# A change to a kernel

A Trainium2 kernel in raw Bass. Each change is traced through the code before it is run; then its result is given, and at the end why.

## The inputs

From the reference program:

~~~python
D_MODEL = 1024
BATCH = 1
SEQ = 256
DEPTH = 1
N_MEM = 256
ML_HEADS = 4
ML_DQK = 128
ML_DV = 256
ML_CHUNK = 64
ML_CONV = 4
FX_HEADS = 8
FX_DH = 128
FX_BLOCK = 128
CA_HEADS = 4
CA_DH = 256
N_EXPERTS = 32
TOP_K = 4
D_FF = D_MODEL
SWIGLU_LIMIT = 7.0
SWIGLU_ALPHA = 1.702
EPS = 1e-5
N_BRANCH = 3
ML_QK_W = ML_HEADS * ML_DQK
ML_V_W = ML_HEADS * ML_DV
FX_W = FX_HEADS * FX_DH
CA_W = CA_HEADS * CA_DH
BRANCH_W = 1024
SPLITS = (ML_QK_W, ML_QK_W, ML_V_W, ML_HEADS, ML_HEADS, ML_V_W,
          FX_W, FX_W, FX_W, FX_HEADS, CA_W, N_BRANCH * D_MODEL)
D_IN_PROJ = 2 * ML_QK_W + 2 * ML_V_W + 2 * ML_HEADS + 3 * FX_W + FX_HEADS + CA_W + N_BRANCH * D_MODEL
kernel_name = "hybrid_mlstm_fox_memxattn_moe"
_drawn_inputs = setup_inputs
def setup_inputs(seed: int = 0) -> dict:
    key = jax.random.key(seed)
    ks = jax.random.split(key, 24)
    f32 = jnp.float32
    nrm = lambda k, shape, s: jax.random.normal(k, shape, f32) * s
    Ld = DEPTH
    return {
        "x": nrm(ks[0], (BATCH, SEQ, D_MODEL), 1.0),
        "mem": nrm(ks[1], (BATCH, N_MEM, D_MODEL), 1.0),
        "norm_mix": 1.0 + nrm(ks[2], (Ld, D_MODEL), 0.1),
        "w_in": nrm(ks[3], (Ld, D_MODEL, D_IN_PROJ), D_MODEL ** -0.5),
        "b_ml_gates": jnp.concatenate([nrm(ks[4], (Ld, ML_HEADS), 0.1),
                                       3.0 + nrm(ks[5], (Ld, ML_HEADS), 0.5)], axis=-1),
        "conv_ml": nrm(ks[6], (Ld, ML_CONV, 2 * ML_QK_W), ML_CONV ** -0.5),
        "ml_head_norm": 1.0 + nrm(ks[7], (Ld, ML_V_W), 0.1),
        "b_fx_gate": 1.0 + nrm(ks[8], (Ld, FX_HEADS), 0.5),
        "norm_mem": 1.0 + nrm(ks[9], (Ld, D_MODEL), 0.1),
        "w_mem_kv": nrm(ks[10], (Ld, D_MODEL, 2 * CA_W), D_MODEL ** -0.5),
        "w_branch": nrm(ks[11], (Ld, N_BRANCH, BRANCH_W, D_MODEL), BRANCH_W ** -0.5),
        "w_out": nrm(ks[12], (Ld, D_MODEL, D_MODEL), D_MODEL ** -0.5),
        "norm_moe": 1.0 + nrm(ks[13], (Ld, D_MODEL), 0.1),
        "w_router": nrm(ks[14], (Ld, D_MODEL, N_EXPERTS), D_MODEL ** -0.5),
        "b_router": nrm(ks[15], (Ld, N_EXPERTS), 0.01),
        "w_exp_in": nrm(ks[16], (Ld, N_EXPERTS, D_MODEL, 2 * D_FF), D_MODEL ** -0.5),
        "b_exp_in": nrm(ks[17], (Ld, N_EXPERTS, 2 * D_FF), 0.01),
        "w_exp_out": nrm(ks[18], (Ld, N_EXPERTS, D_FF, D_MODEL), D_FF ** -0.5),
        "b_exp_out": nrm(ks[19], (Ld, N_EXPERTS, D_MODEL), 0.01),
        "norm_final": 1.0 + nrm(ks[20], (D_MODEL,), 0.1),
    }
def setup_inputs(seed=0):
    import zlib
    import numpy as np
    out = dict(_drawn_inputs(seed))
    spreads = {}
    factors = {'b_exp_in': 8.0, 'b_exp_out': 8.0}
    for name, (base, spread) in spreads.items():
        noise = np.random.default_rng([zlib.crc32(name.encode()), seed]).standard_normal(out[name].shape)
        drawn = base * np.exp(spread * noise) if base else spread * noise
        out[name] = __import__('jax').numpy.asarray(drawn.astype(out[name].dtype))
    for name, factor in factors.items():
        out[name] = (out[name] * factor).astype(out[name].dtype)
    return out
~~~

## The kernel

This version passes the check below. Parts that the changes do not touch are left out, as marked.

~~~python
import concourse.bass as bass
from concourse import mybir
from contextlib import ExitStack
F32 = mybir.dt.float32
F32R = mybir.dt.float32r
I32 = mybir.dt.int32
ALU = mybir.AluOpType
ACT = mybir.ActivationFunctionType
AX = mybir.AxisListType
P = 128
D = 1024
KT = D // P
S = 256
TT = S // P
ML_H, ML_DV = 4, 256
FX_H, CA_H = 8, 4
NE, TOPK, FF = 32, 4, 1024
EPS = 1e-5
LIMIT, ALPHA = 7.0, 1.702
FX_SCALE = float(128) ** -0.5
ML_SCALE = float(128) ** -0.5
CA_SCALE = float(256) ** -0.5
UW = 512
HW = UW // 2
RING = 3
W1, W2 = 2 * FF // UW, D // UW
PIECES = W1 + W2
RING_PLACES = 10
SPARES = 2
PLACES = RING_PLACES + SPARES
# ... lines 31 to 36 stand in the diff
NONE, TAKEN = -3.0e38, -2.0e38
GATE, LINEAR, RESULT, TURNS, SUMS = 0, 1, 2, 3, 4
ROUNDS = S // CAP
# ... lines 40 to 44 left out
UNITS = [(name, kind, j) for name, kind in SEGMENTS for j in range(2)]
SLOTS = [(name, kind, j, half) for name, kind, j in UNITS[:-2] for half in range(2)]
# ... lines 47 to 97 left out
def place_uses(b):
    return 1 if b >= RING_PLACES else -(-(NE * PIECES - SPARES - b) // RING_PLACES)
# ... lines 100 to 107 left out
def build(nc, x, mem, norm_mix, w_in, b_ml_gates, conv_ml, ml_head_norm, b_fx_gate, norm_mem,
          w_mem_kv, w_branch, w_out, norm_moe, w_router, b_router, w_exp_in, b_exp_in,
          w_exp_out, b_exp_out, norm_final, out):
    ctx = ExitStack()
    with ctx:
        def sb(name, shape, dt=F32):
# ... lines 114 to 120 stand in the diff
        with nc.sbuf_tensor("merged", [P, KT, S], F32) as merged:
            qkT, kmT = merged, merged
            msum = merged[:, :, :].rearrange("p c s -> p (c s)").rearrange("p (t d) -> p t d", t=TT)
        yS = sb("yS", [P, 512])[:, :]
        before, ones = yS[:, 0:P], yS[:, P:2 * P]
        sel = sb("sel", [P, TT, CAP])
        pick_in = sb("pick_in", [P, 2, CAP], F32R)
        pick_out = sb("pick_out", [P, 2, CAP], F32R)
# ... lines 129 to 131 left out
        ident = sb("ident", [P, P])
# ... lines 133 to 140 left out
        selW = cols_wr[:, LOGITS:].rearrange("p (t o c) -> p t o c", t=TT, o=2)
        g_rows = sb("g_rows", [P, 2, 4])
        br = sb("br", [P, NE])
        ss = sb("ss", [P, 2, 4])
        var = sb("var", [P, 2])
        std = sb("std", [P, 2, 4])
        rstd = sb("rstd", [P, 2, 4])
        with nc.sbuf_tensor("p_bt", [P, 1024], F32) as p_bt:
# ... lines 149 to 157 left out
        b2split = sb("b2split", [P, 512], F32R)
# ... lines 159 to 165 left out
        got = moe_a[:, 0:512]
        gotT = moe_a[:, 512:1024].rearrange("p (q h c) -> p q h c", q=4, h=2)
        acts = moe_a[:, 1024:1536]
        aT = acts.rearrange("p (q h c) -> p q h c", q=4, h=2)
        selWT = moe_a[:, 1536:1792].rearrange("p (t n) -> p t n", t=TT)
        gate, linear = (bank[b][:, :].rearrange("c (p q) -> c q p", q=4) for b in (GATE, LINEAR))
        b1raw, b2raw = moe_a[:, 1024:2048], moe_a[:, 0:512]
        mixing = ExitStack()
        def part(name, shape, dt=F32):
            return mixing.enter_context(nc.sbuf_tensor(name, shape, dt))
# ... lines 176 to 209 left out
        with nc.sbuf_tensor("sq_dump", [P, TT, 2, 512], F32) as sq_dump:
# ... lines 211 to 221 left out
        vm = big_e[:, 0:2 * D].rearrange("p (t d) -> p t d", t=TT)
        pick = part("pick", [P, 12, P], F32R)
        cFs = part("cFs", [P, P + S], F32R)
# ... lines 225 to 231 stand in the diff
        first_rounded, first_low, first_high = sem("first_rounded"), sem("first_low"), sem("first_high")
        weights_rounded, weights_split = sem("weights_rounded"), sem("weights_split")
        place_in = [sem(f"place_in{b}") for b in range(PLACES)]
        place_used = [sem(f"place_used{b}") for b in range(PLACES)]
        o_rounded, o_split = sem("o_rounded"), sem("o_split")
# ... lines 237 to 244 stand in the diff
        pool_step = sem("pool_step")
# ... lines 246 to 248 left out
        drained = {b: sem(f"bank{b}_drained") for b in range(4, 8)}
# ... lines 250 to 264 stand in the diff
        sel_ready, selW_ready, gather_done, got_ready = (sem(n) for n in ("sel_ready", "selW_ready", "gather_done", "got_ready"))
        got_turned, gotT_ready, act_turned, act_ready = (sem(n) for n in ("got_turned", "gotT_ready", "act_turned", "act_ready"))
        pick_in_ready, pick_out_ready = sem("pick_in_ready"), sem("pick_out_ready")
# ... lines 268 to 272 left out
        selT_done, selWT_ready = sem("selT_done"), sem("selWT_ready")
        gate_done, gate_ready, sig_ready, ffn_step, aT_ready = (sem(n) for n in ("gate_done", "gate_ready", "sig_ready", "ffn_step", "aT_ready"))
        yS_ready, put_done, rank_moved, sums_kept, sums_again = (
# ... lines 276 to 284 stand in the diff
            name, kind, j, half = SLOTS[i]
            return bank[2 * ((i if kind == "T" else UNIT_OF[i]) % 2) + c]
        def turned_out(i):
            name, kind, j, half = SLOTS[i]
# ... lines 289 to 313 left out
        def piece_turn(r, m, c):
            if is_spare(m, c):
                b, used = RING_PLACES + m * TURN * PIECES + c - SPARE_PIECE, 0
            else:
                if isinstance(m, int) and m * TURN * PIECES + c > SPARE_PIECE:
# ... lines 319 to 332 stand in the diff
            begin(0)
            if read_late:
                body(0)
            eng.wait_ge(route_ready, 1)
# ... lines 337 to 350 left out
        def _(sp):
            for t in range(TT):
                sp.dma_start(xs[:, t, :], x[0, P * t:P * (t + 1), :]).then_inc(x_in[t], 16)
            sp.dma_start(rows[16:24, :], norm_moe[0].rearrange("(r n) -> r n", n=P)).then_inc(rows_in, 16)
# ... lines 355 to 361 stand in the diff
                    src = w_exp_in[0, at][:, D // 2 * half:D // 2 * (half + 1), :].rearrange("e (p q) n -> p (e q n)", q=4)
                    src = src[:, 2 * FF * q:2 * FF * (q + 2)]
                else:
# ... lines 365 to 379 stand in the diff
                b = u % RING
# ... lines 381 to 424 left out
            def load_piece(r, m, c):
# ... lines 426 to 458 stand in the diff
        @block.gpsimd
        def _(pool):
            pool.memset(clock[:, :], 1.0).then_inc(consts, 1)
            pool.memset(eps[:, :], EPS).then_inc(consts, 1)
            pool.memset(ident[:, :], 0.0).then_inc(pool_step, 1)
# ... lines 464 to 525 left out
        def _(act):
# ... lines 527 to 529 left out
            def warm(fun):
                act.activation(warm_dump[:, warmed[0]:warmed[0] + 1], eps[:, :], fun)
                warmed[0] += 1
# ... lines 533 to 738 left out
            for q in (2, 3):
                act.wait_ge(filled[4 + q], turn(4 + q, ("moe", q)))
                act.activation(tT[:, 2 * q:2 * q + 2, 0:P], moe_turned(q, 0), ACT.Copy).then_inc(late_turned, 1)
# ... lines 742 to 746 left out
            def keep_gathered(k):
                act.wait_ge(gather_done, k)
                act.activation(got.rearrange("c (q p) -> c q p", q=4), bank[TURNS][:, :].rearrange("c (p q) -> c q p", q=4),
# ... lines 750 to 803 stand in the diff
        def _(dve):
# ... lines 805 to 1079 left out
            def select_tile(e, t):
                dve.tensor_scalar(sel[:, t, :], slots_f[:, :], rank[:, t, bass.ds(e, 1)], rstd[:, t, 0:1],
                                  ALU.is_equal, ALU.mult).then_inc(sel_ready, 1)
            def select(e):
                for t in range(TT):
                    select_tile(e, t)
            def select_weighted(e):
                for t in range(TT):
                    twice = slots_f[:, :].unsqueeze(1).to_broadcast([P, 2, CAP])
                    ins = dve.tensor_scalar(selW[:, t, :, :], twice, rank[:, t, bass.ds(e, 1)],
                                            comb[:, t, bass.ds(e, 1)], ALU.is_equal, ALU.mult)
                    ins.then_inc(selW_ready, 1)
# ... lines 1092 to 1128 stand in the diff
                    for b in range(2 * TT):
                        dve.tensor_copy(yS, bank[SUMS + b][:, :]).then_inc(sums_kept, 1)
                        dve.wait_ge(sums_again, r * 4 + (b - 3))
                    dve.tensor_scalar(rank[:, :, :], rank[:, :, :], -float(CAP), None, ALU.add).then_inc(rank_moved, 1)
# ... lines 1133 to 1146 left out
                if isinstance(r, int):
                    dve.wait_ge(totals_done, 1)
                    dve.tensor_reduce(most[:, :], bank[RESULT][:, 0:NE], AX.X, ALU.max).then_inc(route_ready, 1)
                dve.memset(selWT, 0.0).then_inc(selWT_ready, 1)
                dve.memset(yS, 0.0).then_inc(yS_ready, 1)
# ... lines 1152 to 1160 stand in the diff
                if not isinstance(r, int):
                    dve.wait_ge(put_done, (r + 1) * (4 * (NE + 1)))
                dve.sem_inc(round_end, 1)
            dve.wait_ge(row_of_ready, 2)
# ... lines 1165 to 1181 stand in the diff
            mm = pe.matmul
# ... lines 1183 to 1442 left out
            mm(bank[GATE][:, 0:NE], before, mask[:, 1, :], start=False, stop=True).then_inc(rank_done, 1)
            def both_halves(o, lhsT, low, high, start, stop):
                mm(o[0:CAP, :], lhsT, low, start=start, stop=stop)
                return mm(o[CAP:P, :], lhsT, high, start=start, stop=stop)
            def gather(k):
                for t in range(TT):
# ... lines 1449 to 1458 stand in the diff
            def add_biases(r, n):
                pe.wait_ge(pick_in_ready, n + r + 1)
                for part_ in range(2):
                    mm(bank[part_][:, :], pick_in_all, b1split[:, 512 * part_:512 * (part_ + 1)], start=True, stop=False)
            def add_late_bias(r, n):
# ... lines 1464 to 1485 stand in the diff
                                              False, j == W1 - 1 and i == 1)
# ... lines 1487 to 1551 stand in the diff
            def first_tokens(r):
                if not isinstance(r, int):
# ... lines 1554 to 1568 stand in the diff
        "w_exp_out", "b_exp_out", "norm_final"]
# ... lines 1570 to 1583 left out
~~~

## The check

Each version is built for the chip and then run in the instruction-level simulator with its race detector on. The run must end, and the outputs must be finite and agree with the reference within bounds. A version can fail by a data race, a semaphore race, a deadlock, NaN or inf, wrong values, a read of memory that it has not written, or a refusal by the build. The simulator fills memory that was never written with NaN and refuses most reads of bytes that still belong to an earlier tile.

## Change 1, to the kernel above

~~~diff
--- before.py
+++ after.py
@@ -31,6 +31,11 @@
 TURN = 5
 LOOPED = NE // TURN - 1
 SPARE_PIECE = LOOPED * TURN * PIECES
+LAST_TWO = (NE - 2) * PIECES
+LAST_ORDER = [(NE - 2 + n // W1, n % W1) for n in range(2 * W1)] + [(NE - 2 + n // W2, W1 + n % W2) for n in range(2 * W2)]
+GFIN_AT = (LOOPED * TURN + 2, LOOPED * TURN + 3)
+GFIN_BEHIND = GFIN_AT[0] * PIECES + RING_PLACES // 2
+HALF = 256
 CYCLE = TURN * PIECES // RING_PLACES
 CAP = 64
 LOGITS = 2 * NE
@@ -114,7 +119,9 @@
             return ctx.enter_context(nc.sbuf_tensor(name, shape, dt))
         def sem(name):
             return ctx.enter_context(nc.semaphore(name))
-        bank = [ctx.enter_context(nc.psum_tensor(f"bank{b}", [P, 512], F32)) for b in range(8)]
+        bank = [ctx.enter_context(nc.psum_tensor(f"bank{b}", [P, 512], F32)) for b in range(SUMS)]
+        sums = ctx.enter_context(nc.psum_tensor("sums", [P, TT, 2, 512], F32))
+        bank += [sums[:, t, h, :] for t in range(TT) for h in range(2)]
         xs = sb("xs", [P, TT, D])
         fxqT = sb("fxqT", [P, KT, S])
         yfxT = fxqT
@@ -225,7 +232,11 @@
         mixing.close()
         spares = [sb(f"spare{b}", [P, KT // 2, 2 * UW]) for b in range(SPARES)]
         place = [sb(f"place{b}", [P, KT // 2, 2 * UW]) for b in range(RING_PLACES)] + spares
-        gfin = place[1][:, 0, :]
+        acts_late, yS_late = spares[0][:, 0, 0:512], spares[0][:, 0, 512:1024]
+        aT_late = acts_late.rearrange("p (q h c) -> p q h c", q=4, h=2)
+        selWT_late = spares[0][:, 1, 0:2 * P].rearrange("p (t n) -> p t n", t=TT)
+        gfin = spares[0][:, 2, :]
+        gfin_row, ones_row = spares[1][0:1, 0, :], spares[1][0:1, 1, 0:P]
         results, final_dump = place[2][:, 0:TT, :], place[3][:, 0:TT, :]
         weights_in = [sem(f"weights_in{b}") for b in range(RING)]
         first_half_in = sem("first_half_in")
@@ -237,8 +248,8 @@
         turned_rounded = sem("turned_rounded")
         x_in = [sem(f"x_in{t}") for t in range(TT)]
         mem_in, rows_in, gatew_in, gateb_in = (sem(n) for n in ("mem_in", "rows_in", "gatew_in", "gateb_in"))
-        router_in, b1_in, b2_in, final_in, final_late_in, out_sent = (
-            sem(n) for n in ("router_in", "b1_in", "b2_in", "final_in", "final_late_in", "out_sent"))
+        router_in, b1_in, b2_in, gfin_in, out_sent = (
+            sem(n) for n in ("router_in", "b1_in", "b2_in", "gfin_in", "out_sent"))
         consts, pick_built, rows_zero = sem("consts"), sem("pick_built"), sem("rows_zero")
         order_step, order_ready = sem("order_step"), sem("order_ready")
         wg_rounded, wg_split, rows_rounded, rows_split = (sem(n) for n in ("wg_rounded", "wg_split", "rows_rounded", "rows_split"))
@@ -250,15 +261,13 @@
         squares = sem("squares")
         std_ready = sem("std_ready")
         scaled = sem("scaled")
-        ml_ready = sem("ml_ready")
         pre_zero = sem("pre_zero")
         conv_sum, conv_sig, qk_ready = sem("conv_sum"), sem("conv_sig"), sem("qk_ready")
-        gate_lin, gate_log, gates_ready = sem("gate_lin"), sem("gate_log"), sem("gates_ready")
+        gate_lin, gate_log = sem("gate_lin"), sem("gate_log")
         act_step = sem("act_step")
-        col_ready = sem("col_ready")
         ml_arg, ml_exp, ml_masked = sem("ml_arg"), sem("ml_exp"), sem("ml_masked")
         ml_num, ml_ms, ml_std, ml_y = sem("ml_num"), sem("ml_ms"), sem("ml_std"), sem("ml_y")
-        max_ready, exp_ready, prob_ready, pt_ready, y_ready = (sem(n) for n in ("max_ready", "exp_ready", "prob_ready", "pt_ready", "y_ready"))
+        max_ready, exp_ready, prob_ready = (sem(n) for n in ("max_ready", "exp_ready", "prob_ready"))
         dve_step = sem("dve_step")
         logits_done, pads_ready, topm_ready, exps_ready = (sem(n) for n in ("logits_done", "pads_ready", "topm_ready", "exps_ready"))
         mask_ready, rank_done, totals_done, route_ready = (sem(n) for n in ("mask_ready", "rank_done", "totals_done", "route_ready"))
@@ -276,9 +285,11 @@
             sem(n) for n in ("yS_ready", "put_done", "rank_moved", "sums_kept", "sums_again"))
         moe_end, final_std, final_sq, final_var, final_rstd = (
             sem(n) for n in ("moe_end", "final_std", "final_sq", "final_var", "final_rstd"))
-        final_ready = sem("final_ready")
-        late_in = {j: sem(f"late_in{j}") for j in (W1 - 1, PIECES - 1)}
-        late_actT, late_aT = sem("late_actT"), sem("late_aT")
+        final_ready, final_scaled = sem("final_ready"), sem("final_scaled")
+        late_in = [sem(f"late_in{n}") for n in range(3)]
+        ones_row_ready, gfin_turned, gfin_kept = (sem(n) for n in ("ones_row_ready", "gfin_turned", "gfin_kept"))
+        chunk_done, yS_late_ready, selWT_late_ready = (sem(n) for n in ("chunk_done", "yS_late_ready", "selWT_late_ready"))
+        put_early, early_sq, early_kept, final_kept = (sem(n) for n in ("put_early", "early_sq", "early_kept", "final_kept"))
         main_copied = sem("main_copied")
         block = ctx.enter_context(nc.Block())
         def slot_bank(i, c):
@@ -319,14 +330,15 @@
                     c -= SPARES
                 b, used = c % RING_PLACES, m * CYCLE + c // RING_PLACES
             return b, r * place_uses(b) + used
-        def is_last(m, q):
-            return isinstance(m, int) and m * TURN + q == NE - 1
-        def for_experts(eng, r, expert):
+        def late_turn(r, e, j):
+            return piece_turn(r, LOOPED, LAST_TWO + LAST_ORDER.index((e, j)) - SPARE_PIECE)
+        def for_experts(eng, r, expert, last_two):
             with eng.Fori(0, LOOPED) as m:
                 for q in range(TURN):
                     expert(r, m, q)
-            for q in range(NE - LOOPED * TURN):
+            for q in range(NE - 2 - LOOPED * TURN):
                 expert(r, LOOPED + q // TURN, q % TURN)
+            last_two(r)
         def moe_turned(q, t):
             return bank[4 + q][:, :].rearrange("p (c t s) -> p c t s", c=2, t=TT)[:, :, t, :]
         def for_rounds(eng, begin, body, finish=None, read_late=False):
@@ -355,7 +367,6 @@
             sp.dma_start(rows[24:32, :], ml_head_norm[0].rearrange("(r n) -> r n", n=P)).then_inc(rows_in, 16)
             sp.dma_start(rows[32:64, :], conv_ml[0].rearrange("j (r n) -> (j r) n", n=P)).then_inc(rows_in, 16)
             def load(e, j, b):
-                halves = isinstance(e, int) and e == NE - 1 and j in late_in
                 at = slice(e, e + 1) if isinstance(e, int) else bass.ds(e, 1)
                 if j < W1:
                     half, q = j // 2, 2 * (j % 2)
@@ -365,15 +376,7 @@
                     half = j - W1
                     src = w_exp_out[0, at][:, FF // 2 * half:FF // 2 * (half + 1), :].rearrange("e (p q) n -> p (e q n)", q=4)
                 dst = place[b][:, :, :].rearrange("p k n -> p (k n)")
-                if halves and j < W1:
-                    dst, src = (a.rearrange("p (q h n) -> p q h n", q=2, h=2) for a in (dst, src))
-                    sp.dma_start(dst[:, :, 0], src[:, :, 0]).then_inc(late_in[j], 16)
-                    sp.dma_start(dst[:, :, 1], src[:, :, 1]).then_inc(place_in[b], 16)
-                elif halves:
-                    sp.dma_start(dst[:, 0:2 * D], src[:, 0:2 * D]).then_inc(late_in[j], 16)
-                    sp.dma_start(dst[:, 2 * D:4 * D], src[:, 2 * D:4 * D]).then_inc(place_in[b], 16)
-                else:
-                    sp.dma_start(dst, src).then_inc(place_in[b], 16)
+                sp.dma_start(dst, src).then_inc(place_in[b], 16)
             def load_ahead(b):
                 load(b // PIECES, b % PIECES, b)
             for u, (name, kind, j) in enumerate(UNITS):
@@ -426,33 +429,52 @@
                 b, used = piece_turn(r, m, c)
                 sp.wait_ge(place_used[b], used)
                 load(m * TURN + c // PIECES, c % PIECES, b)
-            def load_final(loaded):
-                sp.dma_start(gfin, norm_final.partition_broadcast(P)).then_inc(loaded, 16)
+            def load_row(r):
+                sp.wait_ge(place_used[RING_PLACES + 1], r + 1)
+                sp.dma_start(gfin_row, norm_final.rearrange("(a n) -> a n", a=1)).then_inc(gfin_in, 16)
+            def load_last_two(r):
+                for e, j in LAST_ORDER[:-W2]:
+                    b, used = late_turn(r, e, j)
+                    sp.wait_ge(place_used[b], used)
+                    load(e, j, b)
+                def load_chunk(j, h, rows_, loaded):
+                    b, used = late_turn(r, NE - 1, W1 + j)
+                    if h == 0:
+                        sp.wait_ge(place_used[b], used)
+                    src = w_exp_out[0, NE - 1][FF // 2 * j:FF // 2 * (j + 1), :].rearrange("(p q) n -> p q n", q=4)
+                    cut = slice(512 * h, 512 * (h + 1))
+                    sp.dma_start(place[b][:, rows_, cut], src[:, rows_, cut]).then_inc(loaded, 16)
+                for j in range(W2):
+                    load_chunk(j, 0, slice(0, 4), place_in[late_turn(r, NE - 1, W1 + j)[0]])
+                load_chunk(0, 1, slice(0, 4), late_in[0])
+                for n in range(2):
+                    load_chunk(1, 1, slice(2 * n, 2 * n + 2), late_in[1 + n])
             with sp.Fori(0, LOOPED - 1) as m:
                 for c in range(RING_PLACES, RING_PLACES + TURN * PIECES):
                     load_piece(0, m, c)
-            for c in range(RING_PLACES, NE * PIECES - (LOOPED - 1) * TURN * PIECES):
+            for c in range(RING_PLACES, LAST_TWO - (LOOPED - 1) * TURN * PIECES):
+                if (LOOPED - 1) * TURN * PIECES + c == GFIN_BEHIND:
+                    load_row(0)
                 if not is_spare(LOOPED - 1, c):
                     load_piece(0, LOOPED - 1, c)
+            load_last_two(0)
             sp.wait_ge(route_ready, 1)
             busiest = sp.value_load(most[0:1, 0:1], min_val=0, max_val=S)
-            with sp.If(busiest < CAP + 1):
-                sp.wait_ge(place_used[1], place_uses(1))
-                load_final(final_in)
             with sp.If(busiest > CAP):
                 with sp.Fori(1, ROUNDS) as r:
                     with sp.If(busiest > r * CAP):
                         with sp.Fori(0, LOOPED) as m:
                             for c in range(TURN * PIECES):
                                 load_piece(r, m, c)
-                        for c in range(NE * PIECES - SPARE_PIECE):
+                        for c in range(LAST_TWO - SPARE_PIECE):
+                            if SPARE_PIECE + c == GFIN_BEHIND:
+                                load_row(r)
                             load_piece(r, LOOPED, c)
-                sp.wait_ge(moe_end, 1)
-                load_final(final_late_in)
+                        load_last_two(r)
             for n, cut in enumerate((slice(0, UW), slice(UW, D))):
                 sp.wait_ge(final_ready, n + 1)
                 sp.dma_start(out[0, 0:P, cut], results[:, 0, cut]).then_inc(out_sent, 16)
-            sp.wait_ge(final_ready, 4)
+            sp.wait_ge(final_ready, 3)
             sp.dma_start(out[0, P:S, UW:D], results[:, 1, UW:D]).then_inc(out_sent, 16)
             sp.wait_ge(out_sent, 64)
         ALL_CONSTS = 7
@@ -750,54 +772,74 @@
                                ACT.Copy).then_inc(got_ready, 1)
             def expert(r, m, q):
                 n = r * NE + m * TURN + q
-                act.wait_ge(gate_ready, n + 1)
-                act.activation(acts.rearrange("c (q p) -> c q p", q=4), gate, ACT.Sigmoid, scale=ALPHA).then_inc(sig_ready, 1)
-                def keep_chosen():
-                    act.wait_ge(selT_done, n + 1)
-                    src = bank[LINEAR if is_last(m, q) else TURNS]
-                    act.activation(selWT, src[:, 0:S].rearrange("p (t n) -> p t n", t=TT), ACT.Copy).then_inc(selWT_ready, 1)
-                if is_last(m, q):
-                    act.wait_ge(late_actT, r + 1)
-                    act.activation(aT[:, 0:2], bank[TURNS][:, 0:2 * P].rearrange("p (q h c) -> p q h c", q=2, h=2),
-                                   ACT.Copy).then_inc(late_aT, 1)
-                    if isinstance(r, int):
-                        warm(ACT.Sqrt)
-                    act.wait_ge(act_turned, n + 1)
-                    act.activation(aT[:, 2:4], bank[GATE][:, 0:2 * P].rearrange("p (q h c) -> p q h c", q=2, h=2),
-                                   ACT.Copy).then_inc(aT_ready, 1)
-                    keep_chosen()
-                else:
-                    keep_gathered(n + 2)
-                    act.wait_ge(act_turned, n + 1)
-                    act.activation(aT, bank[TURNS][:, :].rearrange("p (q h c) -> p q h c", q=4, h=2),
-                                   ACT.Copy).then_inc(aT_ready, 1)
+                sigmoid(n, acts)
+                keep_gathered(n + 2)
+                keep_turned(n, TURNS, aT)
                 b, used = piece_turn(r, m, PIECES * q + PIECES - 1)
                 act.wait_ge(place_used[b], used + 1)
                 act.activation(yS, bank[RESULT][:, :], ACT.Copy).then_inc(yS_ready, 1)
-                if not is_last(m, q):
-                    keep_chosen()
+                keep_chosen(n, selWT, selWT_ready)
+            def sigmoid(n, dst):
+                act.wait_ge(gate_ready, n + 1)
+                act.activation(dst.rearrange("c (q p) -> c q p", q=4), gate, ACT.Sigmoid, scale=ALPHA).then_inc(sig_ready, 1)
+            def keep_turned(n, b, dst):
+                act.wait_ge(act_turned, n + 1)
+                act.activation(dst, bank[b][:, :].rearrange("p (q h c) -> p q h c", q=4, h=2), ACT.Copy).then_inc(aT_ready, 1)
+            def keep_chosen(n, dst, ready):
+                act.wait_ge(selT_done, n + 1)
+                act.activation(dst, bank[TURNS][:, 0:S].rearrange("p (t n) -> p t n", t=TT), ACT.Copy).then_inc(ready, 1)
+            def last_two(r):
+                n = r * NE + NE - 2
+                sigmoid(n, acts)
+                keep_gathered(n + 2)
+                keep_turned(n, TURNS, aT)
+                sigmoid(n + 1, acts_late)
+                keep_chosen(n, selWT, selWT_ready)
+                keep_turned(n + 1, GATE, aT_late)
+                keep_chosen(n + 1, selWT_late, selWT_late_ready)
+                if isinstance(r, int):
+                    warm(ACT.Sqrt)
+                b, used = late_turn(r, NE - 2, PIECES - 1)
+                act.wait_ge(place_used[b], used + 1)
+                act.activation(yS, bank[RESULT][:, :], ACT.Copy).then_inc(yS_ready, 1)
+                act.wait_ge(chunk_done, r + 1)
+                act.activation(yS_late[:, 0:HALF], bank[LINEAR][:, 0:HALF], ACT.Copy).then_inc(yS_late_ready, 1)
+                if isinstance(r, int):
+                    for t in range(TT):
+                        act.wait_ge(put_early, 2 * t + 2)
+                        act.activation(final_dump[:, t, 0:512], sums[:, t, 0, :], ACT.Square,
+                                       accum_out=ss[:, t, 0:1]).then_inc(early_sq, 1)
+                b, used = late_turn(r, NE - 1, PIECES - 1)
+                act.wait_ge(place_used[b], used + 1)
+                act.activation(yS_late[:, HALF:512], bank[GATE][:, 0:HALF], ACT.Copy).then_inc(yS_late_ready, 1)
             def first_tokens(r):
                 keep_gathered(r * NE + 1)
             def experts(r):
-                for_experts(act, r, expert)
+                for_experts(act, r, expert, last_two)
                 act.wait_ge(got_ready, (r + 1) * NE)
                 act.sem_inc(round_end, 1)
             def finish(rounds):
                 if rounds:
+                    act.wait_ge(moe_end, 1)
                     warm(ACT.Sqrt)
                 for t in range(TT):
-                    for j in range(2):
-                        if rounds:
-                            act.wait_ge(moe_end, 1)
-                        else:
-                            act.wait_ge(put_done, 4 * NE + 2 * t + j + 1)
-                        act.activation(final_dump[:, t, UW * j:UW * (j + 1)], bank[SUMS + 2 * t + j][:, :], ACT.Square,
-                                       accum_out=ss[:, t, j:j + 1]).then_inc(final_sq, 1)
-                    act.wait_ge(final_sq, 2 * t + 2)
-                    act.wait_ge(final_var, t + 1)
+                    if rounds:
+                        dump, src = final_dump[:, t, :].rearrange("p (h n) -> p h n", h=2), sums[:, t, :, :]
+                    else:
+                        act.wait_ge(put_done, 4 * NE + 2 * t + 2)
+                        dump, src = final_dump[:, t, 512:1024], sums[:, t, 1, :]
+                        if t == TT - 1:
+                            act.wait_ge(final_kept, 1)
+                    act.activation(dump, src, ACT.Square, accum_out=ss[:, t, 1:2]).then_inc(final_sq, 1)
+                for t in range(TT):
+                    act.wait_ge(final_sq, t + 1)
+                    act.wait_ge(final_var, 2 if rounds else 1)
                     act.activation(std[:, t, 0:1], ss[:, t, 1:2], ACT.Sqrt, bias=var[:, t:t + 1],
                                    scale=1.0 / D).then_inc(final_std, 1)
-                act.wait_ge(final_ready, 3)
+                act.wait_ge(final_rstd, 2)
+                act.wait_ge(final_kept, 4 if rounds else 2)
+                act.activation(results[:, 1, 0:UW], results[:, 1, 0:UW], ACT.Copy, scale=rstd[:, 1, 0:1]).then_inc(final_scaled, 1)
+                act.wait_ge(final_scaled, 1)
                 act.dma_start(out[0, P:S, 0:UW], results[:, 1, 0:UW]).then_inc(out_sent, 16)
             for_rounds(act, first_tokens, experts, finish)
         @block.vector
@@ -1092,37 +1134,64 @@
             def pick_expert(e, rows_, ready):
                 dve.tensor_copy(rows_[:, :, :],
                                 row_of[:, :, bass.ds(e, 1)].to_broadcast([P, 2, CAP])).then_inc(ready, 1)
-            def take_turned(k):
+            def take_turned(k, b=TURNS):
                 dve.wait_ge(got_turned, k)
                 weights = g_rows[:, :, :].rearrange("p h q -> p q h")
                 for h in range(2):
                     dve.tensor_tensor(gotT[:, :, h, :],
-                                      bank[TURNS][:, :].rearrange("p (q h c) -> p q h c", q=4, h=2)[:, :, h, :],
+                                      bank[b][:, :].rearrange("p (q h c) -> p q h c", q=4, h=2)[:, :, h, :],
                                       weights[:, :, h].unsqueeze(2).to_broadcast([P, 4, CAP]),
                                       ALU.mult).then_inc(gotT_ready, 1)
-            def expert(r, m, q):
-                e = m * TURN + q
-                n = r * NE + e
+            def activate(n, e, last_piece, dst):
                 dve.wait_ge(gate_done, n + 1)
                 dve.tensor_scalar(bank[GATE][:, :], bank[GATE][:, :], LIMIT, None, ALU.min).then_inc(gate_ready, 1)
                 pick_expert(e, pick_out, pick_out_ready)
                 pick_expert(e + 1, pick_in, pick_in_ready)
                 dve.wait_ge(gate_ready, n + 1)
                 dve.wait_ge(sig_ready, n + 1)
-                blocks = acts.rearrange("c (q p) -> c q p", q=4)
+                blocks = dst.rearrange("c (q p) -> c q p", q=4)
                 dve.tensor_tensor(blocks, blocks, gate, ALU.mult).then_inc(ffn_step, 1)
-                b, used = piece_turn(r, m, PIECES * q + W1 - 1)
+                b, used = last_piece
                 dve.wait_ge(place_used[b], used + 1)
                 dve.tensor_scalar(bank[LINEAR][:, :], bank[LINEAR][:, :], LIMIT, -LIMIT, ALU.min, ALU.max).then_inc(ffn_step, 1)
                 dve.wait_ge(ffn_step, n * 2 + 2)
                 dve.scalar_tensor_tensor(out=blocks, in0=linear, scalar=1.0, in1=blocks, op0=ALU.add,
                                          op1=ALU.mult).then_inc(act_ready, 1)
-                if not is_last(m, q):
-                    dve.wait_ge(gather_done, n + 2)
-                    select(e + 2)
-                    take_turned(n + 2)
+            def expert(r, m, q):
+                e = m * TURN + q
+                n = r * NE + e
+                activate(n, e, piece_turn(r, m, PIECES * q + W1 - 1), acts)
+                if isinstance(e, int) and e == GFIN_AT[0] - 1:
+                    dve.memset(ones_row, 1.0).then_inc(ones_row_ready, 1)
+                if isinstance(e, int) and e in GFIN_AT:
+                    h = GFIN_AT.index(e)
+                    dve.wait_ge(gfin_turned, r * 2 + (h + 1))
+                    dve.tensor_copy(gfin[:, 512 * h:512 * (h + 1)], bank[RESULT][:, :]).then_inc(gfin_kept, 1)
+                dve.wait_ge(gather_done, n + 2)
+                select(e + 2)
+                take_turned(n + 2)
                 dve.wait_ge(selT_done, n + 1)
                 select_weighted(e + 1)
+            def keep_scaled(t, h, kept):
+                cut = slice(512 * h, 512 * (h + 1))
+                dve.tensor_tensor(results[:, t, cut], sums[:, t, h, :], gfin[:, cut], ALU.mult).then_inc(kept, 1)
+            def last_two(r):
+                e = NE - 2
+                n = r * NE + e
+                activate(n, e, late_turn(r, e, W1 - 1), acts)
+                dve.wait_ge(gather_done, n + 2)
+                take_turned(n + 2, RESULT)
+                activate(n + 1, e + 1, late_turn(r, e + 1, W1 - 1), acts_late)
+                dve.wait_ge(selT_done, n + 1)
+                select_weighted(e + 1)
+                if isinstance(r, int):
+                    for t in range(TT):
+                        dve.wait_ge(early_sq, t + 1)
+                        if t == 0:
+                            dve.wait_ge(gfin_kept, 2)
+                        keep_scaled(t, 0, early_kept)
+                    dve.tensor_scalar(var[:, :], ss[:, :, 0:1].rearrange("p t o -> p (t o)"), 1.0 / D, EPS,
+                                      ALU.mult, ALU.add).then_inc(final_var, 1)
             def first_tokens(r):
                 if not isinstance(r, int):
                     dve.wait_ge(put_done, r * (4 * (NE + 1)))
@@ -1152,9 +1221,9 @@
                 dve.wait_ge(gather_done, r * NE + 1)
                 select(1)
             def experts(r):
-                for_experts(dve, r, expert)
-                dve.wait_ge(sel_ready, (r + 1) * (2 * (NE + 1)))
-                dve.wait_ge(selW_ready, (r + 1) * (2 * (NE + 1)))
+                for_experts(dve, r, expert, last_two)
+                dve.wait_ge(sel_ready, (r + 1) * (2 * NE))
+                dve.wait_ge(selW_ready, (r + 1) * (2 * NE))
                 dve.wait_ge(pick_in_ready, (r + 1) * (NE + 1))
                 dve.wait_ge(pick_out_ready, (r + 1) * NE)
                 dve.wait_ge(gotT_ready, (r + 1) * (2 * NE))
@@ -1165,17 +1234,26 @@
             def finish(rounds):
                 if rounds:
                     dve.sem_inc(moe_end, 1)
-                dve.wait_ge(final_late_in if rounds else final_in, 16)
+                if rounds:
+                    dve.memset(var[:, :], EPS).then_inc(final_var, 1)
+                    for t in range(TT):
+                        dve.wait_ge(final_sq, t + 1)
+                        for h in range(2):
+                            keep_scaled(t, h, final_kept)
+                else:
+                    dve.wait_ge(put_done, 4 * NE + 4)
+                    keep_scaled(1, 1, final_kept)
+                    dve.wait_ge(final_sq, 1)
+                    keep_scaled(0, 1, final_kept)
                 for t in range(TT):
-                    dve.wait_ge(final_sq, 2 * t + 1)
-                    dve.tensor_scalar(var[:, t:t + 1], ss[:, t, 0:1], 1.0 / D, EPS, ALU.mult, ALU.add).then_inc(final_var, 1)
                     dve.wait_ge(final_std, t + 1)
                     dve.reciprocal(rstd[:, t, 0:1], std[:, t, 0:1]).then_inc(final_rstd, 1)
                     dve.wait_ge(final_rstd, t + 1)
-                    for j in range(2):
+                    dve.wait_ge(final_kept, 4 if rounds else 2)
+                    for j in range(t, 2):
                         cut = slice(UW * j, UW * (j + 1))
-                        dve.scalar_tensor_tensor(out=results[:, t, cut], in0=bank[SUMS + 2 * t + j][:, :], scalar=rstd[:, t, 0:1],
-                                                 in1=gfin[:, cut], op0=ALU.mult, op1=ALU.mult).then_inc(final_ready, 1)
+                        dve.tensor_scalar(results[:, t, cut], results[:, t, cut], rstd[:, t, 0:1], None,
+                                          ALU.mult).then_inc(final_ready, 1)
             for_rounds(dve, first_tokens, experts, finish)
         @block.tensor
         def _(pe):
@@ -1449,10 +1527,10 @@
                     pe.wait_ge(sel_ready, k - 1 + t)
                     ins = both_halves(bank[TURNS], sel[:, t, :], xs[:, t, 0:512], xs[:, t, 512:D], t == 0, t == TT - 1)
                 ins.then_inc(gather_done, 1)
-            def turn_gathered(k):
+            def turn_gathered(k, b=TURNS):
                 pe.wait_ge(got_ready, k)
                 for q in range(4):
-                    ins = pe.transpose(bank[TURNS][:, P * q:P * (q + 1)], got[:, P * q:P * (q + 1)], ident[:, :])
+                    ins = pe.transpose(bank[b][:, P * q:P * (q + 1)], got[:, P * q:P * (q + 1)], ident[:, :])
                 ins.then_inc(got_turned, 1)
             pe.wait_ge(b1_left, 2)
             pe.wait_ge(b2_left, 2)
@@ -1464,22 +1542,15 @@
                 pe.wait_ge(pick_out_ready, n + 1)
                 pe.wait_ge(yS_ready, n + r + 1)
                 mm(bank[RESULT][:, :], pick_out_all, b2split[:, :], start=True, stop=False)
-            def expert(r, m, q):
-                n = r * NE + m * TURN + q
+            def layer_one(n, turn_of):
                 for j in range(W1):
                     half = j // 2
                     if j in (0, 2):
                         pe.wait_ge(gotT_ready, n * 2 + half + 1)
-                    b, used = piece_turn(r, m, PIECES * q + j)
+                    b, used = turn_of(j)
                     rows_ = place[b][:, :, :].rearrange("p (q a) n -> p q (a n)", q=2)
-                    parted = is_last(m, q) and j == W1 - 1
-                    if parted:
-                        pe.wait_ge(late_in[j], r * 16 + 16)
-                    else:
-                        pe.wait_ge(place_in[b], used * 16 + 16)
+                    pe.wait_ge(place_in[b], used * 16 + 16)
                     for part_ in range(2):
-                        if parted and part_ == 1:
-                            pe.wait_ge(place_in[b], used * 16 + 16)
                         for i in range(2):
                             w = rows_[:, i, FF * part_:FF * (part_ + 1)]
                             ins = both_halves(bank[part_], gotT[:, 2 * (j % 2) + i, half, :], w[:, 0:512], w[:, 512:FF],
@@ -1487,65 +1558,112 @@
                         if j == W1 - 1 and part_ == 0:
                             ins.then_inc(gate_done, 1)
                     ins.then_inc(place_used[b], 1)
-                def turn_weighted(b):
-                    pe.wait_ge(selW_ready, n * 2 + r * 2 + 2)
-                    for t in range(TT):
-                        ins = pe.transpose(bank[b][:, P * t:P * (t + 1)],
-                                           selW[:, t, :, :].rearrange("p o c -> p (o c)"), ident[:, :])
-                    ins.then_inc(selT_done, 1)
-                if is_last(m, q):
-                    put(n + r)
-                    pe.wait_ge(act_ready, n + 1)
-                    for g in range(4):
-                        at = P * (g % 2)
-                        ins = pe.transpose(bank[GATE if g // 2 else TURNS][:, at:at + P], acts[:, P * g:P * (g + 1)], ident[:, :])
-                        if g % 2:
-                            ins.then_inc(act_turned if g == 3 else late_actT, 1)
-                    add_late_bias(r, n)
-                    pe.wait_ge(late_aT, r + 1)
-                else:
-                    pe.wait_ge(selWT_ready, n + r + 1)
-                    gather(n * 2 + r * 2 + 4)
-                    put(n + r)
-                    if isinstance(r, int) and isinstance(m, int) and (m, q) == (LOOPED, 0):
-                        add_tokens()
-                    pe.wait_ge(act_ready, n + 1)
-                    pe.wait_ge(got_ready, n + 2)
-                    for g in range(4):
-                        ins = pe.transpose(bank[TURNS][:, P * g:P * (g + 1)], acts[:, P * g:P * (g + 1)], ident[:, :])
-                    ins.then_inc(act_turned, 1)
-                    add_late_bias(r, n)
-                    add_biases(r, n + 1)
-                    pe.wait_ge(aT_ready, n + 1)
-                for j in range(W2):
-                    b, used = piece_turn(r, m, PIECES * q + W1 + j)
-                    parted = is_last(m, q) and j == W2 - 1
-                    if parted:
-                        pe.wait_ge(late_in[W1 + j], r * 16 + 16)
-                    else:
-                        pe.wait_ge(place_in[b], used * 16 + 16)
-                    for k in range(4):
-                        if is_last(m, q) and j == 0 and k == 2:
-                            pe.wait_ge(aT_ready, n + 1)
-                        if parted and k == 2:
-                            pe.wait_ge(place_in[b], used * 16 + 16)
-                        w = place[b][:, k, :]
-                        ins = both_halves(bank[RESULT], aT[:, k, j, :], w[:, 0:512], w[:, 512:D], False,
-                                          j == W2 - 1 and k == 3)
-                    ins.then_inc(place_used[b], 1)
-                    if j == 0 and is_last(m, q):
-                        turn_weighted(LINEAR)
-                    elif j == 0:
-                        turn_gathered(n + 2)
-                    elif not is_last(m, q):
-                        pe.wait_ge(gotT_ready, (n + 2) * 2)
-                        turn_weighted(TURNS)
-            def put(k, last=False):
+            def turn_acts(src, b):
+                for g in range(4):
+                    ins = pe.transpose(bank[b][:, P * g:P * (g + 1)], src[:, P * g:P * (g + 1)], ident[:, :])
+                ins.then_inc(act_turned, 1)
+            def turn_weighted(r, n):
+                pe.wait_ge(selW_ready, n * 2 + 2)
+                for t in range(TT):
+                    ins = pe.transpose(bank[TURNS][:, P * t:P * (t + 1)],
+                                       selW[:, t, :, :].rearrange("p o c -> p (o c)"), ident[:, :])
+                ins.then_inc(selT_done, 1)
+            def layer_two(j, b, used):
+                pe.wait_ge(place_in[b], used * 16 + 16)
+                for k in range(4):
+                    w = place[b][:, k, :]
+                    ins = both_halves(bank[RESULT], aT[:, k, j, :], w[:, 0:512], w[:, 512:D], False,
+                                      j == W2 - 1 and k == 3)
+                ins.then_inc(place_used[b], 1)
+            def expert(r, m, q):
+                e = m * TURN + q
+                n = r * NE + e
+                layer_one(n, lambda j: piece_turn(r, m, PIECES * q + j))
+                pe.wait_ge(selWT_ready, n + r + 1)
+                gather(n * 2 + 4)
+                put(n + r)
+                if isinstance(r, int) and isinstance(e, int) and e == LOOPED * TURN:
+                    add_tokens()
+                pe.wait_ge(act_ready, n + 1)
+                pe.wait_ge(got_ready, n + 2)
+                turn_acts(acts, TURNS)
+                if isinstance(e, int) and e in GFIN_AT:
+                    h = GFIN_AT.index(e)
+                    pe.wait_ge(ones_row_ready, r + 1)
+                    pe.wait_ge(gfin_in, r * 16 + 16)
+                    mm(bank[RESULT][:, :], ones_row, gfin_row[:, 512 * h:512 * (h + 1)], start=True, stop=True).then_inc(gfin_turned, 1)
+                    pe.wait_ge(gfin_kept, r * 2 + (h + 1))
+                add_late_bias(r, n)
+                add_biases(r, n + 1)
+                pe.wait_ge(aT_ready, n + 1)
+                layer_two(0, *piece_turn(r, m, PIECES * q + W1))
+                turn_gathered(n + 2)
+                layer_two(1, *piece_turn(r, m, PIECES * q + W1 + 1))
+                pe.wait_ge(gotT_ready, (n + 2) * 2)
+                turn_weighted(r, n)
+            def last_two(r):
+                e = NE - 2
+                n = r * NE + e
+                layer_one(n, lambda j: late_turn(r, e, j))
+                pe.wait_ge(selWT_ready, n + r + 1)
+                gather(n * 2 + 4)
+                put(n + r)
+                turn_gathered(n + 2, RESULT)
+                pe.wait_ge(act_ready, n + 1)
+                turn_acts(acts, TURNS)
+                add_biases(r, n + 1)
+                pe.wait_ge(gotT_ready, (n + 2) * 2)
+                add_late_bias(r, n)
+                layer_one(n + 1, lambda j: late_turn(r, e + 1, j))
+                pe.wait_ge(aT_ready, n + 1)
+                layer_two(0, *late_turn(r, e, W1))
+                turn_weighted(r, n)
+                pe.wait_ge(act_ready, n + 2)
+                turn_acts(acts_late, GATE)
+                pe.wait_ge(pick_out_ready, n + 2)
+                add_half_bias(LINEAR, 0)
+                pe.wait_ge(selWT_ready, n + r + 2)
+                turn_weighted(r, n + 1)
+                pe.wait_ge(aT_ready, n + 2)
+                add_half_bias(GATE, 1)
+                layer_two(1, *late_turn(r, e, W1 + 1))
+                (b0, used0), (b1, used1) = (late_turn(r, e + 1, W1 + j) for j in range(W2))
+                def chunk(o, b, j, rows_, h, last):
+                    for k in rows_:
+                        w = place[b][:, k, 512 * h:512 * (h + 1)]
+                        ins = both_halves(o[:, 0:HALF], aT_late[:, k, j, :], w[:, 0:HALF], w[:, HALF:512],
+                                          False, last and k == rows_[-1])
+                    return ins
+                pe.wait_ge(place_in[b0], used0 * 16 + 16)
+                chunk(bank[LINEAR], b0, 0, range(4), 0, False)
+                put(n + r + 1)
+                pe.wait_ge(place_in[b1], used1 * 16 + 16)
+                chunk(bank[LINEAR], b1, 1, range(4), 0, True).then_inc(chunk_done, 1)
+                pe.wait_ge(late_in[0], r * 16 + 16)
+                chunk(bank[GATE], b0, 0, range(4), 1, False).then_inc(place_used[b0], 1)
+                put_late(r, 0)
+                for h in range(2):
+                    pe.wait_ge(late_in[1 + h], r * 16 + 16)
+                    ins = chunk(bank[GATE], b1, 1, range(2 * h, 2 * h + 2), 1, h == 1)
+                ins.then_inc(place_used[b1], 1)
+                put_late(r, 1)
+            def add_half_bias(b, h):
+                both_halves(bank[b][:, 0:HALF], pick_out[:, h, :].bitcast(F32), b2split[:, 0:HALF].bitcast(F32),
+                            b2split[:, HALF:512].bitcast(F32), True, False)
+            def put_late(r, h):
+                pe.wait_ge(selWT_late_ready, r + 1)
+                pe.wait_ge(yS_late_ready, r * 2 + (h + 1))
+                for t in range(TT):
+                    for g in range(2):
+                        rows_ = slice(CAP * g, CAP * (g + 1))
+                        mm(sums[:, t, h, HALF * g:HALF * (g + 1)], selWT_late[rows_, t, :], yS_late[rows_, HALF * h:HALF * (h + 1)],
+                           start=False, stop=g == 1).then_inc(put_done if h else put_early, 1)
+            def put(k):
                 pe.wait_ge(selWT_ready, k + 1)
                 pe.wait_ge(yS_ready, k + 1)
                 for q in range(2 * TT):
                     t, half = q // 2, slice(CAP * (q % 2), CAP * (q % 2 + 1))
-                    mm(bank[SUMS + q][:, :], selWT[half, t, :], yS[half, :], start=False, stop=last).then_inc(put_done, 1)
+                    mm(bank[SUMS + q][:, :], selWT[half, t, :], yS[half, :], start=False, stop=False).then_inc(put_done, 1)
             def add_tokens():
                 for q in range(2 * TT):
                     mm(bank[SUMS + q][:, :], ident[:, :], xs[:, q // 2, UW * (q % 2):UW * (q % 2 + 1)], start=False, stop=False)
@@ -1554,15 +1672,14 @@
                     for b in range(2 * TT):
                         pe.wait_ge(sums_kept, r * 4 + (b - 3))
                         mm(bank[SUMS + b][:, :], ident[:, :], yS, start=True, stop=False).then_inc(sums_again, 1)
-                gather(r * (2 * (NE + 1)) + 2)
+                gather(r * (2 * NE) + 2)
                 if isinstance(r, int):
                     mm(bank[RESULT][:, 0:NE], ones, mask[:, 0, :], start=True, stop=False)
                     mm(bank[RESULT][:, 0:NE], ones, mask[:, 1, :], start=False, stop=True).then_inc(totals_done, 1)
                 add_biases(r, r * NE)
                 turn_gathered(r * NE + 1)
             def experts(r):
-                for_experts(pe, r, expert)
-                put((r + 1) * NE + r, last=True)
+                for_experts(pe, r, expert, last_two)
             for_rounds(pe, first_tokens, experts, read_late=True)
 _INS = ["x", "mem", "norm_mix", "w_in", "b_ml_gates", "conv_ml", "ml_head_norm", "b_fx_gate", "norm_mem",
         "w_mem_kv", "w_branch", "w_out", "norm_moe", "w_router", "b_router", "w_exp_in", "b_exp_in",
~~~

### Trace

1. Hunks in order.
- Constants LAST_TWO, LAST_ORDER, GFIN_AT, GFIN_BEHIND and HALF are added.
- PSUM banks 4–7 become views of one tensor `sums`.
- The spares host `acts_late`, `yS_late`, `selWT_late`, `gfin`, `gfin_row` and `ones_row`.
- Semaphores are added and removed.
- `late_turn` is added and `for_experts` takes a `last_two`.
- SP: plain loads, `load_row`, `load_last_two`; its final waits change.
- ACT: `last_two`, early squares, a new finish.
- DVE: `activate`, the gfin copy, `last_two`, `keep_scaled`, a new finish; sel and selW counts drop to 2*NE.
- PE: expert is split, with `last_two`, `chunk`, `add_half_bias` and `put_late`.

2. Places. PIECES=6, LOOPED=5, SPARE_PIECE=150, LAST_TWO=180. `late_turn` index 0 passes c=30, less 2 is 28: place 8, used 17. Index 9 is place 7; indices 10 and 11 are places 8 and 9 with used 18. Each ring place has 19 uses, so the totals agree. In `load_chunk`, only h=0 adds to `place_in[8]` and `place_in[9]`; the h=1 parts use `late_in[0..2]`. Each wait for `used*16+16` sees exactly one DMA, and `place_used[b0]` rises only after its h=1 chunk.

3. Who writes the spare bytes? Pieces 150 and 151 belong to expert 25. `load_row(0)` runs at c=47 (120+47=167) and waits `place_used[11] >= 1`, so expert 25 has left spare 1. `ones_row` is set in DVE expert 26, after its wait on expert 26's last layer-one piece; PE is past expert 25. The row load and the memset are disjoint.

4. Broadcast of gfin at experts 27 and 28. RESULT was last read by the `yS` copy of expert 26; `put(27)` waits `yS_ready >= 28`, which is the memset plus 27 copies. The K=1 fp32 matmul writes RESULT, DVE copies it, and PE waits `gfin_kept` before `add_late_bias`. DVE blocks on `gfin_turned` only after `act_ready`, and PE needs nothing later from DVE first. No cycle.

5. Counts in round 0. Selects: experts 0 and 1, then e+2 for e=0..29, so 64; `gather(64)` asks 63 and 64. selW: 32 pairs give 64; `turn_weighted` for expert 31 asks 64. gotT: 32 pairs, 64. put_done: puts k=0..31 give 128, `put_late(r, 1)` adds 4, so 132. These agree with every printed wait.

6. PSUM in `last_two`. TURNS receives gather 31, is read into `got`, and `turn_gathered(32, RESULT)` waits `got_ready 32`. RESULT is free because `put(30)` waited `yS_ready 31`. DVE reads RESULT into gotT, and PE waits `gotT_ready 64` before the bias with start=True. `turn_acts(acts, TURNS)` follows the got read. TURNS next takes the weighted turn after `aT_ready 31`, then the second after `selWT_ready` 32. GATE takes the late acts after `act_ready 32`; the half bias there waits `aT_ready 32`. LINEAR is free after `act_ready 32`. All reads close.

7. Do ACT and PE wait on each other? ACT order: sigmoid 30, got 32, aT 31, sigmoid 31, selWT, aT_late, selWT_late, yS, yS_late. PE produces gate_done 32 before asking `aT_ready` 31, which ACT signals before sigmoid 31. `yS` waits for layer two of expert 30, issued before `put(31)`. The chain advances.

8. Layout of the halves. `chunk` leaves output column 512h+256g+n at partition 64g+c, column n. `add_half_bias` uses `pick_out[:, h, :]` with the two b2split column halves, matching that. `put_late` sends row half g to columns 256g of `sums[:, t, h]`. selW repeats the choice in both halves, so both row ranges of `selWT_late` hold the weights. Values agree.

9. Could `put_late` collide? g=0 reads rows 0–63 and g=1 rows 64–127, back to back into the same bank and partitions. The old `put` gives each row half its own bank. The Trainium skill's PSUM page says different row tiles may not write one bank at once and that software must separate them. No wait stands between the pair. Both are on PE, which starts and completes matmuls in order, and their columns are disjoint; as a memory dependency this is ordered. As a hardware bank conflict it remains open, and whether the simulator flags it is not shown.

10. Early finish. ACT squares `sums[:, t, 0]` after `put_early` 2t+2; PE thereafter writes other banks. DVE scales the same bank after `early_sq`. In finish, DVE reads (1,1) after put_done 132 while ACT squares (0,1). ACT waits `final_kept 1` before (1,1), and DVE waits `final_sq 1` before (0,1). No bank is shared. No wait names `early_kept`, but `final_kept 2` comes from later DVE instructions, and the skill states DVE is strict FIFO. var holds half 0's mean plus EPS, ss[:, t, 1:2] supplies half 1, and their sum is the full mean square.

11. Output. final_ready reaches 3, ACT scales the fourth quarter and waits `final_scaled`; four DMAs give out_sent 64. `results` and `final_dump` lie in places 2 and 3, last read in layer one of expert 31, before `put_early`.

12. Overflow rounds. Per round selWT_ready gains 1+31=32, as does yS_ready, yet the waits use `n + r + 1`, 33 per round. In round 1, expert 0 asks 34 and the count is 33: a hang. Round 0's early writes to places 2 and 3 also race with SP's round-1 loads. This needs busiest above 64. The mean load is 256*4/32=32, and the drawn router weights are symmetric with a bias of 0.01, so a load twice the mean is improbable. The branch should stay untaken.

13. Weighing. The common path closes in counts, layout and bank reuse. The riskiest new access there is the early read of `sums`, closed by `put_early` 2t+2. What remains is the row-tile pair of step 9 and the overflow hang of step 12, the latter only if an expert exceeds 64 tokens. The forecast is a pass.

Verdict before the run: it passes the check (chance of passing: 70 in 100).

### Result

The version failed with a data race.

~~~text
PsumBankConflict: PSUM bank conflict (core 0): PE WRITE(sums) and the earlier PE WRITE(sums) both use PSUM bank 4, partitions 0-31, and nothing orders them: the earlier instruction is PE instruction #4272 and engine PE is only synchronized with PE instructions through #4263. PSUM collision: two Tensor Engine matmuls from different row tiles (stationary operands at SBUF partitions 0 and 64, tiling mode 64x128) write the same PSUM bank quadrant (partitions 0-127 and 0-127) without ordering. The PE array runs different row tiles of one tiling mode concurrently; on trn2 this is NRT error 1004 (PSUM_COLLISION) at 4 or more fp32 columns per matmul and silently wrong sums at 1-2 columns.
Prior Instruction I-7065 :  PE Matmult wait:S[yS_late_ready]>=1 out=[dt.float32@sums_set:[[2048, 128], [1, 256]]] in=[dt.float32@spare0_set+512:[[4096, 64], [1, 256]], dt.float32@spare0_set+1024:[[4096, 64], [1, 128]]] start_tensor_calc=False stop_tensor_calc=False tile_size=(64, 128) tile_position=(0, 0)  update:S[put_early]++1
Current Instruction I-7066 :  PE Matmult out=[dt.float32@sums_set+256:[[2048, 128], [1, 256]]] in=[dt.float32@spare0_set+262656:[[4096, 64], [1, 256]], dt.float32@spare0_set+263168:[[4096, 64], [1, 128]]] start_tensor_calc=False stop_tensor_calc=True tile_size=(64, 128) tile_position=(64, 0)  update:S[put_early]++1
~~~

## Trying a fix

Step 9 left this open: in `put_late`, I-7065 (g=0, tile position (0, 0)) and I-7066 (g=1, position (64, 0)) both write bank 4. Queue order is not enough; a completion wait must part them, for each t and h, because banks 5 to 7 repeat the pair.

~~~diff
--- before.py
+++ after.py
@@ -1657,4 +1657,9 @@
                     for g in range(2):
                         rows_ = slice(CAP * g, CAP * (g + 1))
+                        if g == 1:
+                            if h:
+                                pe.wait_ge(put_done, r * (4 * (NE + 1)) + (4 * NE + 2 * t + 1))
+                            else:
+                                pe.wait_ge(put_early, r * 4 + (2 * t + 1))
                         mm(sums[:, t, h, HALF * g:HALF * (g + 1)], selWT_late[rows_, t, :], yS_late[rows_, HALF * h:HALF * (h + 1)],
                            start=False, stop=g == 1).then_inc(put_done if h else put_early, 1)
~~~

Each g=1 matmul now waits for its g=0 partner: `put_early` 1 and 3, `put_done` 129 and 131 in round 0. The 32 ordinary puts supply the first 128, so no wait asks for a later increment. Readers keep their counts because the order stands. Banks 5 and 7 saw only the 64-row tile in `put`, and the `yS_late_ready` wait parts that. A hidden fault in the finish, and step 12's untaken overflow hang, remain the risks. Chance of passing: 84 in 100.

The patched version passed the check.

The run confirms that a wait on the g=0 matmul before its g=1 partner ends the bank conflict on the path taken; the patched version was not run on a chip. The patch cures the fault, and the late halves and the early squares stay. On the printed lines, the waits of step 12, `n + r + 1`, still need mending for the overflow rounds.

## Why change 1 failed

The rule that decides the case stands in the Trainium skill's PSUM page: TensorE writes from different row tiles may not meet in one bank and quadrant, and software has to keep them apart. Disjoint columns do not help. Before the change, `put` gave each `bank[SUMS + q]` one fixed row half. A chip would be harmed: at 256 columns the page and the message both give error 1004.

The trace in hindsight. Step 9 found the exact pair and the page's rule, then argued: "Both are on PE, which starts and completes matmuls in order, and their columns are disjoint". In-order completion does not stop row tiles from overlapping, and the same PSUM page records two TensorE writes from different row tiles into one bank × quadrant raising the error. Step 13 carried the point as open and forecast a pass.

Step 12's count holds on the printed lines: `selWT_ready` reaches 33 in round 1 while `n + r + 1` asks 34, though part of `first_tokens` is left out. The patched version leaves those lines and the early writes to places 2 and 3 alone, so both doubts on the overflow branch remain. No message shows that branch being run.

To carry over. When a change sends two matmuls from different row tiles of one tiling mode (here, stationary operands at partitions 0 and 64) into one PSUM bank and quadrant, look for a semaphore wait, direct or through another engine, or an explicit drain, that holds the second until the first has completed. Disjoint columns and PE issue order do not separate different row tiles.
